# A change to a kernel

A Trainium2 kernel in raw Bass for eight cores. Each change is traced through the code before it is run; then its result is given, and at the end why.

## The inputs

From the reference program:

~~~python
D_MODEL = 2048
BATCH = 4
SEQ = 2048
DEPTH = 1
DEC_BATCH = 32
DEC_SEQ = 4
PAST_LEN = 8192
PAGE_SIZE = 128
HEAD_DIM = 128
HEADS_PER_GROUP = 4
DIL_GROUPS = ((128, 1), (512, 4), (2048, 16))
N_GROUPS = len(DIL_GROUPS)
N_HEADS = N_GROUPS * HEADS_PER_GROUP
ATT_WIDTH = N_HEADS * HEAD_DIM
ATT_OUT = HEADS_PER_GROUP * HEAD_DIM
SPAN = 128
ATT_SCALE = HEAD_DIM ** -0.5
ROT_DIM = HEAD_DIM // 4
ROPE_THETA = 500000.0
D_CONV = D_MODEL // 2
CONV_WIDTH = 31
FFN_HIDDEN = ((8 * D_MODEL + 3 * 256 - 1) // (3 * 256)) * 256
NORM_EPS = 1e-6
LN_EPS = 1e-5
IN_COLS = 2 * D_CONV + 3 * ATT_WIDTH + 2 * D_MODEL
kernel_name = "gated_conformer_dilated_swa_decoder_step"
def setup_inputs(seed: int = 0) -> dict:
    key = jax.random.key(seed)
    ks = iter(jax.random.split(key, 40))
    f32 = jnp.float32
    def nrm(shape, scale):
        return jax.random.normal(next(ks), shape, f32) * scale
    inp = {}
    inp['x_prompt'] = nrm((BATCH, SEQ, D_MODEL), 1.0)
    inp['x_sample'] = nrm((DEC_BATCH, DEC_SEQ, D_MODEL), 1.0)
    inp['state_conv'] = nrm((DEPTH, DEC_BATCH, CONV_WIDTH - 1, D_CONV), 1.0)
    for win, _ in DIL_GROUPS:
        wb = min(win, PAST_LEN)
        inp['cache_k_w%d' % win] = nrm((DEPTH, DEC_BATCH, wb, HEADS_PER_GROUP, HEAD_DIM), 1.0)
        inp['cache_v_w%d' % win] = nrm((DEPTH, DEC_BATCH, wb, HEADS_PER_GROUP, HEAD_DIM), 1.0)
    inp['g_mix'] = 1.0 + nrm((DEPTH, D_MODEL), 0.02)
    inp['w_in'] = nrm((DEPTH, D_MODEL, IN_COLS), D_MODEL ** -0.5)
    inp['b_glu'] = nrm((DEPTH, 2 * D_CONV), 0.02)
    inp['w_dw'] = nrm((DEPTH, CONV_WIDTH, D_CONV), CONV_WIDTH ** -0.5)
    inp['b_dw'] = nrm((DEPTH, D_CONV), 0.02)
    inp['ln_g'] = 1.0 + nrm((DEPTH, D_CONV), 0.02)
    inp['ln_b'] = nrm((DEPTH, D_CONV), 0.02)
    inp['w_pw'] = nrm((DEPTH, D_CONV, D_MODEL), D_CONV ** -0.5)
    inp['b_pw'] = nrm((DEPTH, D_MODEL), 0.02)
    inp['w_o_att'] = nrm((DEPTH, ATT_OUT, D_MODEL), ATT_OUT ** -0.5)
    inp['w_out'] = nrm((DEPTH, D_MODEL, D_MODEL), D_MODEL ** -0.5)
    inp['g_ffn'] = 1.0 + nrm((DEPTH, D_MODEL), 0.02)
    inp['w_gate'] = nrm((DEPTH, D_MODEL, FFN_HIDDEN), D_MODEL ** -0.5)
    inp['w_up'] = nrm((DEPTH, D_MODEL, FFN_HIDDEN), D_MODEL ** -0.5)
    inp['w_down'] = nrm((DEPTH, FFN_HIDDEN, D_MODEL), FFN_HIDDEN ** -0.5)
    inp['g_final'] = 1.0 + nrm((D_MODEL,), 0.02)
    return inp
~~~

## The kernel

This version passes the check below. Parts that the changes do not touch are left out, as marked.

~~~python
import contextlib
import numpy as np
import concourse.bass as bass
import concourse.mybir as mybir
from concourse.bass_utils import run_bass_kernel_spmd
F32 = mybir.dt.float32
BF16 = mybir.dt.bfloat16
AF = mybir.ActivationFunctionType
ALU = mybir.AluOpType
AX = mybir.AxisListType
D = 2048
KC = 16
# ... lines 13 to 30 left out
class Sched:
# ... lines 32 to 40 left out
        self.base = {}
# ... lines 42 to 52 left out
    def sbuf(self, name, off, words, dt=F32):
        assert 0 <= off and off + words <= NWORDS, (name, off, words)
        h = self.nc.alloc_sbuf_tensor_at(self.tag + name, [128, words if dt == F32 else 2 * words], dt,
                                         offset=SB_BASE + 4 * off, align_bytes=4)
        self.base[h.name] = off
        return h[:, :]
# ... lines 59 to 69 left out
        rowb = 1
# ... lines 71 to 73 left out
        p0, off = divmod(ap.offset, row)
# ... lines 75 to 100 left out
    def _wait(self, eng, sem, val):
# ... lines 102 to 107 left out
        self.q[eng].append(lambda e: e.wait_ge(s, val))
# ... lines 109 to 171 left out
    def op(self, eng, fn, *_):
        rec = _Rec()
        fn(rec)
        meth, a, kw = rec.call
        outs, ins = self._aps(rec.call)
        wr = [r for r in map(self.region, outs) if r]
        rd = [r for r in map(self.region, ins) if r]
        for sem, val in self._gather(rd, wr, [], []).items():
            self._wait(eng, sem, val)
        nm = 'p_' + eng
        self.cnt[nm] += 1
        s = self.sems[nm]
        self.q[eng].append(lambda e: getattr(e, meth)(*a, **kw).then_inc(s, 1))
        self._note((nm, self.cnt[nm]), eng, rd, wr, [], [], False)
    def dma(self, queue, out, in_, reads=(), writes=(), after=(), **kw):
        names, idx = self.rings[queue]
# ... lines 188 to 203 left out
        self.q[queue].append(lambda e: e.dma_start(out=out, in_=in_, **kw).then_inc(s, 16))
# ... lines 205 to 210 left out
def emit(nc, flag, second, first):
# ... lines 212 to 219 left out
    with nc.Block() as block:
        @block.tensor
        def _(e):
            both(e, 'pe')
        @block.scalar
        def _(e):
            both(e, 'act')
        @block.vector
        def _(e):
            both(e, 'dve')
        @block.gpsimd
        def _(e):
            both(e, 'pool')
        @block.sync
        def _(e):
            both(e, 'sp')
def v3(ap, a):
    return ap.rearrange("p (a b) -> p a b", a=a)
# ... lines 238 to 258 left out
CW = 232
HB = 1056 + 12288
def emit_role(nc, sems, PS, io, second):
    H = second
    SW = 0 if H else 32
    TOK = 1024 + SW
    HTW = 2048 if H else 1056
# ... lines 266 to 349 stand in the diff
            return
        kind, t = order[i]
# ... lines 352 to 354 left out
        else:
            src = io['xhalo' if kind == 'h' else 'xown']
# ... lines 357 to 365 left out
    lidx = {}
    for i, e_ in enumerate(ring):
        lidx[e_] = i
# ... lines 369 to 371 left out
    def wview(L):
        return v3(W[L % 3], 16)
    def load(L, parts=2, after=()):
# ... lines 375 to 378 left out
        if e_[0] in ('p', 'out'):
            src, c0 = (w_in, e_[1]) if e_[0] == 'p' else (io['w_out'], 512 * e_[1])
# ... lines 381 to 394 left out
    t_ = load(0, parts=4)
# ... lines 396 to 412 left out
    def setup_rest():
        S.op('dve', lambda e: e.tensor_copy(out=mb, in_=mst))
        S.op('dve', lambda e: e.memset(onesb, 1.0))
        for i in range(4):
            S.op('dve', lambda e: e.tensor_copy(out=idr[32 * i:32 * i + 32, :], in_=identf[32 * i:32 * i + 32, 32 * i:32 * i + 32]))
        for a in range(3):
            S.op('pe', lambda e: e.transpose(out=PS[3][:, a * 128:(a + 1) * 128], in_=vraw[:, a, :], identity=identf))
# ... lines 420 to 426 stand in the diff
        S.op('act', lambda e: e.activation(out=s_[2], in_=s_[1], func=AF.Exp, scale=-0.5))
        S.op('dve', lambda e: e.scalar_tensor_tensor(out=dst, in0=src, scalar=s_[2], in1=gbc0[0:np_, :], op0=ALU.mult, op1=ALU.mult))
        for j in range(i + 1, len(order)):
            if xslot[j] == xslot[i]:
                xload(j)
                break
    def T(i, half, bank):
        kind, t = order[i]
        np_ = 32 if kind == 's' else 128
        c0 = SC if kind == 's' else (128 * t if kind == 'h' else OWN + 128 * t)
# ... lines 437 to 443 stand in the diff
        else:
            S.op('dve', lambda e: e.tensor_copy(out=dst, in_=src_))
# ... lines 446 to 454 left out
    def rope(b, tb, dst, np_=128):
        i = rctr[0] % 2
        rctr[0] += 1
        a_, b_ = ra[i][0:np_], rb[i][0:np_]
        ps = PS[b][0:np_, :]
        ps3, d3 = v3(ps, 4), v3(dst, 4)
# ... lines 461 to 469 stand in the diff
        for h in range(4):
            S.op('pe', lambda e: e.transpose(out=bk[:, h * 128:(h + 1) * 128], in_=src[:, h * 128:(h + 1) * 128], identity=identb))
# ... lines 472 to 508 left out
    def q_pass(g, first, slot, pre=nothing):
        L = lidx[('p', O1 + 512 * g)]
        blks = blocks_of(0, H)
        off = len(blks) - 8
# ... lines 513 to 523 left out
    def k_pass(g, first, slot):
        L = lidx[('p', O2 + 512 * g)]
# ... lines 526 to 543 left out
    def v_pass(g, first, slot, mid=nothing):
        L = lidx[('p', O3 + 512 * g)]
# ... lines 546 to 587 left out
        for i, blk in enumerate(blks):
# ... lines 589 to 604 left out
                pv(i - 1)
            slot(i)
# ... lines 607 to 651 stand in the diff
            for a in range(8):
                for g in range(4):
                    S.op('pe', lambda e: e.matmul(PS[4 + hf][32 * g:32 * g + 32, :], lhsT=dgc[i_][:, 4 * a + g, :], rhs=U4[i_][:, g, a + 512 * hf:a + 512 * hf + 512], start=(a == 0), stop=(a == 7)))
            S.op('act', lambda e: e.activation(out=cT[:, n, 512 * hf:512 * hf + 512], in_=PS[4 + hf][:, :], func=AF.Identity, bias=vcol(R_BDW + n)))
    def stat_add(n):
# ... lines 657 to 660 left out
        S.op('dve', lambda e: e.tensor_tensor(out=ysum, in0=cT[:, 0, :] if n == 1 else ysum, in1=cT[:, n, :], op=ALU.add))
        S.op('dve', lambda e: e.tensor_tensor(out=ysq, in0=ysq, in1=sqt, op=ALU.add))
# ... lines 663 to 669 stand in the diff
        else:
            S.dma('sp', bass.AP(io['convs'].tensor, 26 * 1024 + 128 * n, [[30 * 1024, 8], [1024, 4], [1, 128]]), rb_)
    def conv_hist(n):
        c_ = uc[n % 2]
        for a in range(2):
            S.op('pe', lambda e: e.transpose(out=PS[6][:, 128 + 120 * a:248 + 120 * a], in_=straw[0:120, a, 128 * n:128 * n + 128], identity=identf[0:120, 0:120]))
        S.op('act', lambda e: e.copy(out=c_[:, :, 0:30], in_=PS[6][:, 128:368].rearrange("p (s r) -> p s r", r=30)))
        S.op('act', lambda e: e.copy(out=c_[:, :, 30:34], in_=u2[n % 2][:, 320:352].rearrange("p (s j) -> p s j", j=4)))
    def conv_sample(n):
        c_ = uc[n % 2]
# ... lines 680 to 684 left out
    def conv_all(n):
        conv(n)
        if not H:
            conv_sample(n)
        stat_add(n)
    def glu_start():
        S.dma('sp', wtap, io['wtap'])
        if not H:
            S.dma('sp', straw[0:120], io['state'].rearrange("(a p) c -> p a c", p=120))
        for i in range(2):
            S.op('dve', lambda e: e.memset(ubb[i][:, 1054:1056], 0.0))
# ... lines 696 to 701 stand in the diff
        for ph in range(4):
            L = lidx[('glu', ph)]
            wa, wb_ = hview(L, 0), hview(L, 1)
            def mm(ti, n4, which, bank):
                c0, nc_ = TGG[ti]
# ... lines 707 to 709 left out
            def ev(ti, n4, pa, pb_):
                c0, nc_ = TGG[ti]
# ... lines 712 to 715 left out
                dst = u2[n % 2][:, 0:nc_] if ti == 2 else ubb[n % 2][:, U0 + c0:U0 + c0 + nc_]
                S.op('dve', lambda e: e.scalar_tensor_tensor(out=dst, in0=PS[pa][:, 0:nc_], scalar=vcol(R_BGLU + n), in1=sg_, op0=ALU.add, op1=ALU.mult))
                if ti == 2:
                    last = nc_ if H else 320
# ... lines 720 to 731 stand in the diff
            if ph == 0:
                pre(0, 0)
# ... lines 734 to 742 left out
            for ti, n4 in seq:
# ... lines 744 to 751 left out
                ev(ti, n4, pa, pa + 1)
                if (ti, n4) in behind:
# ... lines 754 to 759 stand in the diff
        S.op('pe', lambda e: e.matmul(PS[b + 1][:, 0:w_], lhsT=onesf, rhs=ysq[:, c0:c0 + w_], start=True, stop=True))
    def stat_ev(ci, b):
        c0, w_ = TGN[ci]
        m_, v_, t_ = ysum[:, c0:c0 + w_], ysq[:, c0:c0 + w_], tt[0][:, 0:w_]
# ... lines 764 to 798 stand in the diff
            prot[0] += 1
            ws = [wview(lidx[('p', o_ + 512 * g)]) for o_ in (O1, O2, O3)]
# ... lines 801 to 813 left out
            S.dma('sp', bass.AP(sqd[g].tensor, 0, [[512, 8], [4096, 4], [1, 512]]), sqkv[0:32, :], writes=[('sq', g, 0)])
# ... lines 815 to 821 left out
        have = [False] * 3
        bat, kun = [], []
        for g in range(3):
# ... lines 825 to 828 left out
            for ss, ii in lst:
                bat.append((g, ss, ii))
                kun += [(len(bat) - 1, g, s, i, (s - ss[0]) if g == 0 else (i - ii[0])) for s in ss for i in ii]
# ... lines 832 to 839 stand in the diff
            return t[g][ss[0]].rearrange("(p q) c -> p q c", q=GROUPS[g][1])[:, ii[0]:ii[0] + 2, :]
        def kfetch():
            cur = kun[ks['do']][0] if ks['do'] < len(kun) else len(bat)
            while ks['load'] < len(bat) and ks['load'] <= cur + 2:
                g, ss, ii = bat[ks['load']]
                B_ = Kr[ks['load'] % 3]
                if ss is None:
                    if not have[g]:
                        return
                    S.dma('sp', B_[:, 0, :], bass.AP(sqd[g].tensor, 0, [[512, 32], [0, 4], [1, 512]]), reads=[('sq', g, 0)])
                    S.dma('sp', B_[:, 1, :], bass.AP(sqd[g].tensor, 32 * 512, [[0, 4], [512, 32], [1, 512]]), reads=[('sq', g, 1)])
                else:
# ... lines 852 to 864 stand in the diff
            S.op('act', lambda e: e.activation(out=PnA[:, g, :], in_=SnA[:, g, :], func=AF.Exp, scale=SCALE))
            if g == 0:
# ... lines 867 to 871 left out
            S.op('dve', lambda e: e.tensor_tensor(out=v3(PnX, 4), in0=mkap(PnA[:, g, 0:1], [[1, 4], [0, 32]]), in1=mkap(selT[:, 0:1], [[0, 4], [1, 32]]), op=ALU.mult))
            S.op('dve', lambda e: e.tensor_copy(out=PnXb[:, g, :], in_=PnX))
# ... lines 874 to 880 stand in the diff
                    return
                bi, g, s, i, sub = kun[ks['do']]
# ... lines 883 to 886 left out
                B_ = Kr[bi % 3]
                t_ = uP[ks['do'] % 2]
# ... lines 889 to 892 left out
                else:
                    bk = banks[ks['do'] % len(banks)]
                    r = 4 * s + i
                    S.op('pe', lambda e: e.matmul(PS[bk][:, :], lhsT=mkap(idr[0:96, r:r + 1], [[0, 128]]), rhs=q3[g][0:96, :], start=True, stop=True))
                    S.op('dve', lambda e: e.tensor_tensor(out=t_, in0=PS[bk][:, :], in1=B_[:, sub, :], op=ALU.mult))
# ... lines 898 to 936 stand in the diff
            S.op('dve', lambda e: e.tensor_scalar(out=rds, in0=PS[6][:, 0:128], scalar1=1e-38, scalar2=None, op0=ALU.max))
# ... lines 938 to 952 left out
            S.dma('act', d_, s_)
# ... lines 954 to 1027 stand in the diff
        for g in (1, 2):
            tail = q_pass(g, tail, nothing)
            tail = k_pass(g, tail, nothing)
            tail = v_pass(g, tail, nothing)
    else:
# ... lines 1033 to 1070 left out
        def slot_v(n):
            def f(i):
# ... lines 1073 to 1122 stand in the diff
        w2a, w2b = w2v[jh % 2]
        cs = slice(256 * jh, 256 * (jh + 1))
        S.dma('pool', w2a, io['w_pw'][:, cs].rearrange("(k p) n -> p k n", p=128))
        S.dma('pool', w2b, io['w_o'][:, cs].rearrange("(k p) n -> p k n", p=128))
    def tanhs(it):
        return dly[it % (ND + 1)]
    def gate(it):
        n, (c0, nc_) = its[it]
        wsl = slice((n % 2) * 128, (n % 2) * 128 + 128)
        for i in range(2):
            b = 2 * (it % 2) + i
            wg = hview(lidx[('gate', n // 2)], i)
            for k in range(KC):
                S.op('pe', lambda e: e.matmul(PS[b][:, 0:nc_], lhsT=wg[:, k, wsl], rhs=hT[:, k, OWN + c0:OWN + c0 + nc_], start=(k == 0), stop=(k == KC - 1)))
            S.op('act', lambda e: e.activation(out=tanhs(it)[i][:, 0:nc_], in_=PS[b][:, 0:nc_], func=AF.Tanh, scale=0.5))
        if it % PER == PER - 1:
            done(('gate', it // PER))
    def mix(it):
        n, (c0, nc_) = its[it]
# ... lines 1142 to 1156 left out
    if H:
# ... lines 1158 to 1166 left out
        prompt_norm(2)
        prompt_norm(3)
# ... lines 1169 to 1241 stand in the diff
        S.dma('sp', gbc, io['gb'][row:row + 1, :].partition_broadcast(128))
    def load_gs(row):
# ... lines 1244 to 1278 left out
    def out_sample(p):
        bk = pctr[0] % 6
# ... lines 1281 to 1286 left out
    def T5(t):
        for half_ in range(2):
            bk = psb(6 + half_)
            for c in range(8):
                cc = 8 * half_ + c
                S.op('pe', lambda e: e.transpose(out=bk[:, c * 128:(c + 1) * 128], in_=hb5[t % 2][:, cc * 128:(cc + 1) * 128], identity=identb))
            dst, src_ = hfT[:, 8 * half_:8 * half_ + 8, 128 * t:128 * (t + 1)], v3(bk, 8)
# ... lines 1294 to 1298 left out
        bk = psb(6)
# ... lines 1300 to 1306 left out
        dst = HW[hctr[0] % 8].rearrange("p (k n) -> p k n", k=kc)
# ... lines 1308 to 1339 left out
        c0, nc_ = TGN[ci]
# ... lines 1341 to 1368 left out
        bk = 4 + itd[0] % 4
# ... lines 1370 to 1377 left out
    for i, (n4, ci) in enumerate(order_gu):
# ... lines 1379 to 1388 left out
    for hs in range(NHS):
        last = hs == NHS - 1
# ... lines 1391 to 1432 left out
    S.drain('sp')
    return S
def build_program():
    nc = bass.Bass("TRN2", target_bir_lowering=False)
    def din(name, shape, dt=F32):
        return nc.dram_tensor(name, list(shape), dt, kind="ExternalInput").ap()
    def dout(name, shape):
        return nc.dram_tensor(name, list(shape), F32, kind="ExternalOutput").ap()
    io = {}
# ... lines 1442 to 1445 left out
        io[name] = din(name, shape)
# ... lines 1447 to 1461 left out
    io['dnd'] = nc.dram_tensor("dnd", [4, 1024], F32).ap()
    io['sqd'] = [nc.dram_tensor("sqkv%d" % g, [96, 512], F32).ap() for g in range(3)]
    with contextlib.ExitStack() as st:
        sems = {nm: st.enter_context(nc.semaphore(nm)) for nm in Sched.names()}
        PS = [st.enter_context(nc.psum_tensor("ps%d" % i, [128, 512], F32)) for i in range(8)]
        out = []
        for second in (True, False):
            io['tab'] = [tabs[g][:, 0:64 * len(blocks_of(g, second))] for g in range(3)]
            out.append(emit_role(nc, sems, PS, io, second))
# ... lines 1471 to 1485 left out
    cst = np.zeros((128, CW), np.float32)
# ... lines 1487 to 1505 left out
    b, half = c // 2, c % 2
# ... lines 1507 to 1555 left out
        b, half = c // 2, c % 2
# ... lines 1557 to 1589 left out
~~~

## The check

Each version is built for the chip and then run in the instruction-level simulator with its race detector on. The run must end, and the outputs must be finite and agree with the reference within bounds. A version can fail by a data race, a semaphore race, a deadlock, NaN or inf, wrong values, a read of memory that it has not written, or a refusal by the build. The simulator fills memory that was never written with NaN and refuses most reads of bytes that still belong to an earlier tile.

## Change 1, to the kernel above

~~~diff
--- before.py
+++ after.py
@@ -266,84 +266,86 @@
     OWN = 1024 if H else 0
     SC = 1024
     TGN = [(0, 512), (512, 512)] if H else [(0, 352), (352, 352), (704, 352)]
-    TGG = [(0, 352), (352, 352), (704, 350)] if H else TGN
+    TGG = [(0, 286), (286, 384), (670, 384)] if H else TGN
     NC_ = len(TGN)
     S = Sched(nc, sems, PS, 'b' if H else 'a')
     def psb(i):
         return PS[i][:, :].bitcast(BF16)
-    def af(off, n):
-        return S.sbuf('t%d' % len(S.base), off, n)
-    def ab(off, nw):
-        return S.sbuf('t%d' % len(S.base), off, nw, BF16)
+    def af(off, n, name='t'):
+        return S.sbuf(name, off, n)
+    def ab(off, nw, name='t'):
+        return S.sbuf(name, off, nw, BF16)
     o = 0
-    cst = af(0, CW); o += CW
+    cst = af(0, CW, 'cst'); o += CW
     identf, selT = cst[:, 0:128], cst[:, 128:160]
     smask, mnew = cst[:, 160:168], cst[:, 164:166]
     tabS = cst[:, 168:232]
-    identb = ab(o, 64); o += 64
-    onesf = af(o, 128); o += 128
-    onesb = ab(o, 16); o += 16
-    mb = v3(ab(o, 192), 3); o += 192
-    vecT = af(o, 384); o += 384
-    stats = af(o, 16); o += 16
-    idr = ab(o, 16); o += 16
+    identb = ab(o, 64, 'identb'); o += 64
+    onesf = af(o, 128, 'onesf'); o += 128
+    onesb = ab(o, 16, 'onesb'); o += 16
+    mb = v3(ab(o, 192, 'mb'), 3); o += 192
+    vecT = af(o, 384, 'vecT'); o += 384
+    stats = af(o, 16, 'stats'); o += 16
+    idr = ab(o, 16, 'idr'); o += 16
     assert o <= 1056
     eps_norm, eps_ln = stats[:, 12:13], stats[:, 13:14]
     W0_ = 1056
-    W = [ab(W0_ + 4096 * i, 4096) for i in range(3)]
+    W = [ab(W0_ + 4096 * i, 4096, 'W') for i in range(3)]
     H_ = HB
-    hT = v3(ab(H_, 8 * HTW), 16)
+    hT = v3(ab(H_, 8 * HTW, 'hT'), 16)
     X = H_ + 8448
     P = H_ + (16384 if H else 17152)
     R_BGLU, R_BDW, R_LNG, R_LNB, R_BPW, R_WDW = 16, 32, 40, 48, 56, 128
     def vcol(row):
         return vecT[:, row:row + 1]
     ALN = 12288 if H else 12544
-    cT = v3(ab(P + ALN, 4 * TOK), 8)
+    cT = v3(ab(P + ALN, 4 * TOK, 'cT'), 8)
     OT = ALN + 4 * TOK
-    oT = v3(ab(P + OT, 2 * TOK), 4)
-    num = v3(af(P, 4096), 4)
-    den = af(P + 4096, 1024)
+    oT = v3(ab(P + OT, 2 * TOK, 'oT'), 4)
+    num = v3(af(P, 4096, 'num'), 4)
+    den = af(P + 4096, 1024, 'den')
     o = 5120
     nkb = 16 if H else 8
-    kT = [v3(ab(P + o + 256 * i, 256), 4) for i in range(nkb)]; o += 256 * nkb
-    vb = [ab(P + o + 256 * i, 256) for i in range(3)]; o += 768
-    qb = [ab(P + o + 256 * i, 256) for i in range(2)]; o += 512
-    ra = [v3(af(P + o + 128 * i, 128), 4) for i in range(2)]; o += 256
-    rb = [v3(af(P + o + 128 * i, 128), 4) for i in range(2)]; o += 256
-    pT = [[ab(P + o + 512 * i + 256 * j, 256) for j in range(2)] for i in range(2)]; o += 1024
+    kT = [v3(ab(P + o + 256 * i, 256, 'kT'), 4) for i in range(nkb)]; o += 256 * nkb
+    vb = [ab(P + o + 256 * i, 256, 'vb') for i in range(3)]; o += 768
+    qb = [ab(P + o + 256 * i, 256, 'qb') for i in range(2)]; o += 512
+    ra = [v3(af(P + o + 128 * i, 128, 'ra'), 4) for i in range(2)]; o += 256
+    rb = [v3(af(P + o + 128 * i, 128, 'rb'), 4) for i in range(2)]; o += 256
+    pT = [[ab(P + o + 512 * i + 256 * j, 256, 'pT') for j in range(2)] for i in range(2)]; o += 1024
     ntab = [len(blocks_of(g, H)) for g in range(3)]
     if H:
-        qT = v3(ab(P + 16384, 2048), 4)
+        qT = v3(ab(P + 16384, 2048, 'qT'), 4)
         t0 = P + 18432
-        ost = [af(P + 20800 + 512 * i, 512) for i in range(4)]
+        ost = [af(P + 20800 + 512 * i, 512, 'ost') for i in range(4)]
     else:
-        ost = [af(P + o + 512 * i, 512) for i in range(4)]; o += 2048
+        ost = [af(P + o + 512 * i, 512, 'ost') for i in range(4)]; o += 2048
         assert o <= 12544
         t0 = P + 12544
-        qT = v3(ab(P + OT + 2112, 2048), 4)
+        qT = v3(ab(P + OT + 2112, 2048, 'qT'), 4)
     tab = []
     for g in range(3):
-        tab.append(v3(af(t0, 64 * ntab[g]), ntab[g]))
+        tab.append(v3(af(t0, 64 * ntab[g], 'tab'), ntab[g]))
         t0 += 64 * ntab[g]
     if H:
-        xb = [af(P + f, 2048) for f in (16384, 18432, 4096, 6144)]
-        hb = [ab(P + 8224 + 1024 * i, 1024) for i in range(2)]
-        gbc0 = af(P + 20480, 2048)
-        grow = af(P, 2048)[0:1, :]
-        vraw = v3(af(P + 2048, 384), 3)
-        mst = v3(af(P + 2432, 384), 3)
+        xb = [af(P + f, 2048, 'xb') for f in (16384, 18432, 4096, 6144)]
+        hb = [ab(P + f, 1024, 'hb') for f in (8224, 9248, 12288, 13312)]
+        gbc0 = af(P + 20480, 2048, 'gbc0')
+        grow = af(P, 2048, 'grow')[0:1, :]
+        vraw = v3(af(P + 2048, 384, 'vraw'), 3)
+        mst = v3(af(P + 2432, 384, 'mst'), 3)
         order = [('h', 7)] + [('o', t) for t in range(8)] + [('h', t) for t in range(6, -1, -1)]
         xslot = [i % 4 if i < 9 else (i - 8) % 2 for i in range(16)]
+        hslot = [i % 4 if i < 9 else i % 2 for i in range(16)]
     else:
-        xb = [af(P + f, 2048) for f in (0, 2048, 4096)] + [af(X, 2048)]
-        hb = [ab(X + 2048 + 1024 * i, 1024) for i in range(2)]
-        gbc0 = af(X + 4096, 2048)
-        grow = af(X + 6144, 2048)[0:1, :]
-        vraw = v3(af(P + 8960, 384), 3)
-        mst = v3(af(P + 9344, 384), 3)
+        xb = [af(P + f, 2048, 'xb') for f in (0, 2048, 4096)] + [af(X, 2048, 'xb')]
+        hb = [ab(X + 2048 + 1024 * i, 1024, 'hb') for i in range(2)]
+        gbc0 = af(X + 4096, 2048, 'gbc0')
+        grow = af(X + 6144, 2048, 'grow')[0:1, :]
+        vraw = v3(af(P + 8960, 384, 'vraw'), 3)
+        mst = v3(af(P + 9344, 384, 'mst'), 3)
         order = [('o', t) for t in range(8)] + [('s', 0)]
         xslot = [i % 4 for i in range(9)]
+        hslot = [i % 2 for i in range(9)]
     xtok, wtok = {}, {}
     def xload(i):
         if i >= len(order):
@@ -420,7 +422,7 @@
         S.op('act', lambda e: e.copy(out=vecT, in_=PS[3][:, 0:384]))
     def norm(i):
         np_ = 32 if order[i][0] == 's' else 128
-        src, dst = xb[xslot[i]][0:np_, :], hb[i % 2][0:np_, :]
+        src, dst = xb[xslot[i]][0:np_, :], hb[hslot[i]][0:np_, :]
         s_ = [stats[0:np_, 3 * (i % 2) + j:3 * (i % 2) + j + 1] for j in range(3)]
         S.op('act', lambda e: e.activation(out=dst, in_=src, func=AF.Square, accum_out=s_[0]))
         S.op('act', lambda e: e.activation(out=s_[1], in_=s_[0], func=AF.Ln, scale=1.0 / D, bias=eps_norm[0:np_, :]))
@@ -437,7 +439,7 @@
         bk = psb(bank)
         for c in range(8):
             cc = 8 * half + c
-            S.op('pe', lambda e: e.transpose(out=bk[:, c * 128:c * 128 + np_], in_=hb[i % 2][0:np_, cc * 128:(cc + 1) * 128], identity=identb[0:np_, 0:np_]))
+            S.op('pe', lambda e: e.transpose(out=bk[:, c * 128:c * 128 + np_], in_=hb[hslot[i]][0:np_, cc * 128:(cc + 1) * 128], identity=identb[0:np_, 0:np_]))
         dst, src_ = hT[:, 8 * half:8 * half + 8, c0:c0 + np_], v3(bk, 8)[:, :, 0:np_]
         if half:
             S.op('act', lambda e: e.copy(out=dst, in_=src_))
@@ -461,9 +463,9 @@
         cc = mkap(tb[:, 0:32], [[0, 4], [1, 32]])
         ss = mkap(tb[:, 32:64], [[0, 4], [16, 2], [1, 16]])
         sw = mkap(PS[b][0:np_, 16:32], [[128, 4], [-16, 2], [1, 16]])
-        S.op('act', lambda e: e.copy(out=d3[:, :, 32:128], in_=ps3[:, :, 32:128]))
         S.op('dve', lambda e: e.tensor_tensor(out=a_, in0=ps3[:, :, 0:32], in1=cc, op=ALU.mult))
         S.op('dve', lambda e: e.tensor_tensor(out=mkap(b_[:, 0, 0:1], [[32, 4], [16, 2], [1, 16]]), in0=sw, in1=ss, op=ALU.mult))
+        S.op('act', lambda e: e.copy(out=d3[:, :, 32:128], in_=ps3[:, :, 32:128]))
         S.op('dve', lambda e: e.tensor_tensor(out=d3[:, :, 0:32], in0=a_, in1=b_, op=ALU.add))
     def TT(src, dst):
         bk = psb(3)
@@ -607,45 +609,46 @@
         done(('p', O3 + 512 * g))
         return lambda: pv(n_ - 1)
     if H:
-        ysum, ysq, sqt = af(P, TOK), af(P + 1024, TOK), af(P + 2048, TOK)
-        tt = [af(P + 2048 + 512 * i, 512) for i in range(2)]
-        dgc = [ab(P + 3072 + 512 * i, 512).rearrange("p (q c) -> p q c", c=32) for i in range(2)]
+        ysum, ysq, sqt = af(P, TOK, 'ysum'), af(P + 1024, TOK, 'ysq'), af(P + 2048, TOK, 'sqt')
+        tt = [af(P + 2048 + 1024 * i, 1024, 'tt') for i in range(2)]
+        dgc = [ab(P + 3072 + 512 * i, 512, 'dgc').rearrange("p (q c) -> p q c", c=32) for i in range(2)]
         u4o, rdo = 4096, 5120
-        u2 = [af(P + 10272 + 352 * i, 352) for i in range(2)]
-        ubb = [ab(P + 11008 + 528 * i, 528) for i in range(2)]
-        wtap = v3(af(P + 22528, 256), 8)
-        rowb = [af(P + 22784 + 128 * i, 128) for i in range(2)]
+        u2 = [af(P + 10272 + 384 * i, 384, 'u2') for i in range(2)]
+        ubb = [ab(P + 11040 + 528 * i, 528, 'ubb') for i in range(2)]
+        wtap = v3(af(P + 22528, 256, 'wtap'), 8)
+        rowb = [af(P + 22784 + 128 * i, 128, 'rowb') for i in range(2)]
     else:
         u4o, rdo = 0, 6176
-        straw = v3(af(P + 4128, 2048), 2)
-        ysum, ysq, sqt = af(P + 6176, TOK), af(P + 7232, TOK), af(P + 8288, TOK)
-        tt = [af(P + 8288 + 352 * i, 352) for i in range(2)]
-        dgc = [ab(P + 9344 + 512 * i, 512).rearrange("p (q c) -> p q c", c=32) for i in range(2)]
-        ubb = [ab(P + 10368 + 528 * i, 528) for i in range(2)]
-        cpr = af(P + 11424, 992)
+        straw = v3(af(P + 4128, 2048, 'straw'), 2)
+        ysum, ysq, sqt = af(P + 6176, TOK, 'ysum'), af(P + 7232, TOK, 'ysq'), af(P + 8288, TOK, 'sqt')
+        tt = [af(P + 8288 + 352 * i, 352, 'tt') for i in range(2)]
+        dgc = [ab(P + 9344 + 512 * i, 512, 'dgc').rearrange("p (q c) -> p q c", c=32) for i in range(2)]
+        ubb = [ab(P + 10368 + 528 * i, 528, 'ubb') for i in range(2)]
+        cpr = af(P + 11424, 992, 'cpr')
         u_ = OT + 2112
-        u2 = [af(P + u_ + 352 * i, 352) for i in range(2)]
-        uc = [v3(af(P + u_ + 704 + 272 * i, 272), 8) for i in range(2)]
-        wtap = v3(af(P + u_ + 1248, 256), 8)
-        ysf = af(P + u_ + 1760, 32)
-        rowb = [af(P + u_ + 1504 + 128 * i, 128) for i in range(2)]
-    U4 = [v3(ab(P + u4o + 2064 * i, 2064), 4) for i in range(2)]
-    sg = [af(P + ALN + 2 * TOK + TOK + (TOK // 2) * i, 352) for i in range(2)]
-    rdb = [af(P + rdo + 1024 * i, 1024) for i in range(2)]
+        u2 = [af(P + u_ + 352 * i, 352, 'u2') for i in range(2)]
+        uc = [v3(af(P + u_ + 704 + 272 * i, 272, 'uc'), 8) for i in range(2)]
+        wtap = v3(af(P + u_ + 1248, 256, 'wtap'), 8)
+        ysf = af(P + u_ + 1760, 32, 'ysf')
+        rowb = [af(P + u_ + 1504 + 128 * i, 128, 'rowb') for i in range(2)]
+    U4 = [v3(ab(P + u4o + 2064 * i, 2064, 'U4'), 4) for i in range(2)]
+    sg = [af(P + ALN + 2 * TOK + TOK + (TOK // 2) * i, 384, 'sg') for i in range(2)]
+    rdb = [af(P + f, 1024, 'rdb') for f in ((5120, 6144, 7168, 11264) if H else (ALN, ALN + 1024, ALN + 2048, 8288))]
     def prompt_recip():
         S.op('act', lambda e: e.activation(out=den, in_=den, func=AF.Ln))
         S.op('act', lambda e: e.activation(out=den, in_=den, func=AF.Exp, scale=-1.0))
         for h in range(4):
             S.dma('sp', io['dnd'][h:h + 1, :], den[32 * h:32 * h + 1, :], writes=[('dn', h)])
+        for h in range(4):
+            S.dma('sp', rdb[h], io['dnd'][h:h + 1, :].partition_broadcast(128), reads=[('dn', h)])
     def prompt_norm(h):
-        S.dma('sp', rdb[h % 2], io['dnd'][h:h + 1, :].partition_broadcast(128), reads=[('dn', h)])
-        S.op('dve', lambda e: e.tensor_tensor(out=oT[:, h, 0:1024], in0=rdb[h % 2], in1=num[:, h, :], op=ALU.mult))
+        S.op('dve', lambda e: e.tensor_tensor(out=oT[:, h, 0:1024], in0=rdb[h], in1=num[:, h, :], op=ALU.mult))
     def conv_in(n):
         i_ = n % 2
         S.op('dve', lambda e: e.tensor_tensor(out=dgc[i_], in0=mkap(idr, [[0, 32], [1, 32]]), in1=mkap(wtap[:, n, 0:1], [[1, 32], [0, 32]]), op=ALU.mult))
         for g in range(4):
             for i in range(4):
-                S.dma('sp', U4[i_][32 * i:32 * i + 32, g, :], ubb[i_][32 * g:32 * g + 32, 8 * i:8 * i + 1032])
+                S.dma('act' if n >= 6 and not H and i % 2 else 'sp', U4[i_][32 * i:32 * i + 32, g, :], ubb[i_][32 * g:32 * g + 32, 8 * i:8 * i + 1032])
     def conv(n):
         i_ = n % 2
         for hf in range(2):
@@ -663,7 +666,7 @@
     NR = 30 if H else 32
     def rows_out(n):
         rb_ = rowb[n % 2][0:NR, :]
-        S.op('pe', lambda e: e.transpose(out=PS[6][0:NR, 0:128], in_=u2[n % 2][:, 320:320 + NR], identity=identf))
+        S.op('pe', lambda e: e.transpose(out=PS[6][0:NR, 0:128], in_=u2[n % 2][:, TGG[2][1] - NR:TGG[2][1]], identity=identf))
         S.op('act', lambda e: e.copy(out=rb_, in_=PS[6][0:NR, 0:128]))
         if H:
             S.dma('sp', io['convp'][:, 128 * n:128 * n + 128], rb_)
@@ -696,6 +699,12 @@
             if not H:
                 S.op('dve', lambda e: e.memset(ubb[i][:, 0:30], 0.0))
     gctr = [0]
+    later = []
+    def flush():
+        some = bool(later)
+        while later:
+            later.pop(0)()
+        return some
     def glu(pre, mid, slot, half):
         GC = OWN - 30 if H else 0
         U0 = 0 if H else 30
@@ -720,12 +729,12 @@
                     S.op('act', lambda e: e.copy(out=ubb[n % 2][:, U0 + c0:U0 + c0 + last], in_=u2[n % 2][:, 0:last]))
                     conv_in(n)
                     if not H:
-                        conv_hist(n)
-                    rows_out(n)
-            nmajor = ph == 3 and not H
+                        later.append(lambda: conv_hist(n))
+                    later.append(lambda: rows_out(n))
+            nmajor = ph == 3
             if nmajor:
                 seq = [(ti, n4) for n4 in range(2) for ti in range(3)]
-                before, behind = {}, {(0, 0): 4, (0, 1): 5}
+                before, behind = {(2, 1): 6}, {(0, 0): 4, (0, 1): 5}
             else:
                 seq = [(ti, n4) for ti in range(3) for n4 in range(2)]
                 before, behind = ({(2, 1): 2 * ph - 1}, {(1, 1): 2 * ph - 2}) if ph else ({}, {})
@@ -754,6 +763,7 @@
                     conv_all(behind[(ti, n4)])
                 slot(ph, ti, n4)
             done(('glu', ph))
+            if not H: print('glu',ph,ks,vs)
     def stat_mm(ci, b):
         c0, w_ = TGN[ci]
         S.op('pe', lambda e: e.matmul(PS[b][:, 0:w_], lhsT=onesf, rhs=ysum[:, c0:c0 + w_], start=True, stop=True))
@@ -764,35 +774,36 @@
         S.op('dve', lambda e: e.tensor_scalar(out=m_, in0=PS[b][:, 0:w_], scalar1=1.0 / 1024, scalar2=None, op0=ALU.mult))
         S.op('dve', lambda e: e.tensor_tensor(out=t_, in0=m_, in1=m_, op=ALU.mult))
         S.op('dve', lambda e: e.scalar_tensor_tensor(out=v_, in0=PS[b + 1][:, 0:w_], scalar=1.0 / 1024, in1=t_, op0=ALU.mult, op1=ALU.subtract))
-    def ln_rstd():
-        S.op('act', lambda e: e.activation(out=ysq, in_=ysq, func=AF.Ln, bias=eps_ln))
-        S.op('act', lambda e: e.activation(out=ysq, in_=ysq, func=AF.Exp, scale=-0.5))
+    def ln_rstd(c0=0, w_=TOK):
+        v_ = ysq[:, c0:c0 + w_]
+        S.op('act', lambda e: e.activation(out=v_, in_=v_, func=AF.Ln, bias=eps_ln))
+        S.op('act', lambda e: e.activation(out=v_, in_=v_, func=AF.Exp, scale=-0.5))
     lctr = [0]
+    def ln_unit(n, c0, w_):
+        t_ = tt[lctr[0] % 2][:, 0:w_]
+        lctr[0] += 1
+        y_ = cT[:, n, c0:c0 + w_]
+        S.op('dve', lambda e: e.tensor_tensor(out=t_, in0=y_, in1=ysum[:, c0:c0 + w_], op=ALU.subtract))
+        S.op('dve', lambda e: e.tensor_tensor(out=t_, in0=t_, in1=ysq[:, c0:c0 + w_], op=ALU.mult))
+        return lambda: S.op('act', lambda e: e.activation(out=y_, in_=t_, func=AF.Silu, scale=vcol(R_LNG + n), bias=vcol(R_LNB + n)))
     def ln_apply(ci, ns):
-        c0, w_ = TGN[ci]
         for n in ns:
-            t_ = tt[lctr[0] % 2][:, 0:w_]
-            lctr[0] += 1
-            y_ = cT[:, n, c0:c0 + w_]
-            S.op('dve', lambda e: e.tensor_tensor(out=t_, in0=y_, in1=ysum[:, c0:c0 + w_], op=ALU.subtract))
-            S.op('dve', lambda e: e.tensor_tensor(out=t_, in0=t_, in1=ysq[:, c0:c0 + w_], op=ALU.mult))
-            S.op('act', lambda e: e.activation(out=y_, in_=t_, func=AF.Silu, scale=vcol(R_LNG + n), bias=vcol(R_LNB + n)))
+            ln_unit(n, TGN[ci][0], TGN[ci][1])()
     if not H:
-        Kr = [v3(af(X + 1024 * i, 1024), 2) for i in range(3)]
-        uP = [af(X + 3072 + 512 * i, 512) for i in range(2)]
-        q3 = [ab(X + 4096 + 256 * i, 256) for i in range(3)]
-        qlow = [ab(X + 3584 + 256 * i, 256) for i in range(2)]
-        sqkv = af(X + 4864, 512)
-        Vr = [v3(af(X + 5632 + 1024 * i, 1024), 2) for i in range(2)]
-        Vb = [v3(ab(X + 7680 + 512 * i, 512), 2) for i in range(2)]
+        Kr = [v3(af(X + 1024 * i, 1024, 'Kr'), 2) for i in range(3)]
+        uP = [af(X + 3072 + 512 * i, 512, 'uP') for i in range(2)]
+        q3 = [ab(X + 4096 + 256 * i, 256, 'q3') for i in range(3)]
+        qlow = [ab(X + 3584 + 256 * i, 256, 'qlow') for i in range(2)]
+        sqkv = af(X + 4864, 512, 'sqkv')
+        Vb = [v3(ab(X + 5632 + 512 * i, 512, 'Vb'), 2) for i in range(6)]
         so = P + 20956
-        ScA, PcA = v3(af(so, 384), 3), v3(af(so + 384, 384), 3)
-        PcB = v3(ab(so + 768, 192), 3)
-        SnA, PnA = v3(af(so + 960, 12), 3), v3(af(so + 972, 12), 3)
-        PnX = af(so + 984, 128)
-        PnXb = v3(ab(so + 1112, 192), 3)
-        PcSum, rds = af(so + 1304, 128), af(so + 1432, 128)
-        zb = ab(so + 1560, 64)
+        ScA, PcA = v3(af(so, 384, 'ScA'), 3), v3(af(so + 384, 384, 'PcA'), 3)
+        PcB = v3(ab(so + 768, 192, 'PcB'), 3)
+        SnA, PnA = v3(af(so + 960, 12, 'SnA'), 3), v3(af(so + 972, 12, 'PnA'), 3)
+        PnX = af(so + 984, 128, 'PnX')
+        PnXb = v3(ab(so + 1112, 192, 'PnXb'), 3)
+        PcSum, rds = af(so + 1304, 128, 'PcSum'), af(so + 1432, 128, 'rds')
+        zb = ab(so + 1560, 64, 'zb')
         ck, cv, sqd = io['ck'], io['cv'], io['sqd']
         def snew(g):
             b = prot[0] % 3
@@ -832,8 +843,8 @@
             bat.append((g, None, None))
             kun.append((len(bat) - 1, g, None, None, 0))
         ks = {'load': 0, 'do': 0}
-        vs = {'load': 0, 'cast': 0, 'mm': 0}
-        edone = [False] * 3
+        vs = {'load': 0, 'mm': 0, 'slot': 0}
+        edone = [None] * 3
         def cache_src(t, g, ss, ii):
             if g == 0:
                 return t[0][ss[0]:ss[0] + 2].rearrange("s p c -> p s c")
@@ -852,13 +863,13 @@
                     S.dma('sp', B_, cache_src(ck, g, ss, ii))
                 ks['load'] += 1
         def vfetch():
-            while vs['load'] < len(bat) and vs['load'] <= vs['cast'] + 1 and have[bat[vs['load']][0]]:
+            while vs['load'] < len(bat) and vs['load'] <= vs['mm'] + 5 and have[bat[vs['load']][0]]:
                 g, ss, ii = bat[vs['load']]
-                B_ = Vr[vs['load'] % 2]
+                B_ = Vb[vs['load'] % 6]
                 if ss is None:
-                    S.dma('sp', B_[:, 0, :], bass.AP(sqd[g].tensor, 64 * 512, [[0, 4], [512, 32], [1, 512]]), reads=[('sq', g, 2)])
+                    S.dma('pool', B_[:, 0, :], bass.AP(sqd[g].tensor, 64 * 512, [[0, 4], [512, 32], [1, 512]]), reads=[('sq', g, 2)])
                 else:
-                    S.dma('sp', B_, cache_src(cv, g, ss, ii))
+                    S.dma('pool', B_, cache_src(cv, g, ss, ii))
                 vs['load'] += 1
         def exps(g):
             S.op('act', lambda e: e.activation(out=PcA[:, g, :], in_=ScA[:, g, :], func=AF.Exp, scale=SCALE))
@@ -874,7 +885,7 @@
             S.op('dve', lambda e: e.tensor_tensor(out=PcSum, in0=PcA[:, g, :] if g == 0 else PcSum, in1=PnX, op=ALU.add))
             if g:
                 S.op('dve', lambda e: e.tensor_tensor(out=PcSum, in0=PcSum, in1=PcA[:, g, :], op=ALU.add))
-            edone[g] = True
+            edone[g] = vs['slot']
         def kunits(n, banks):
             for _ in range(n):
                 if ks['do'] >= len(kun):
@@ -898,39 +909,34 @@
                     S.op('dve', lambda e: e.tensor_reduce(out=ScA[:, g, r:r + 97:32], in_=v3(t_, 4), axis=AX.X, op=ALU.add))
                 ks['do'] += 1
                 kfetch()
-        def vunits(n=1):
+        def vunits(n=1, lag=3):
+            vs['slot'] += 1
             for _ in range(n):
-                while vs['mm'] < vs['cast']:
-                    g, ss, ii = bat[vs['mm']]
-                    V_ = Vb[vs['mm'] % 2]
-                    last = vs['mm'] == len(bat) - 1
-                    if vs['mm'] == 0:
-                        S.op('dve', lambda e: e.memset(zb, 0.0))
-                        S.op('pe', lambda e: e.matmul(PS[7][:, 0:128], lhsT=identb, rhs=zb, start=True, stop=False))
-                    for h in range(4):
-                        hs = slice(128 * h, 128 * h + 128)
-                        if ss is None:
-                            S.op('pe', lambda e: e.matmul(PS[7][:, 32 * h:32 * h + 32], lhsT=V_[:, 0, hs], rhs=PnXb[:, g, 32 * h:32 * h + 32], start=False, stop=(last and h == 3)))
-                        elif g == 0:
-                            for a, s in enumerate(ss):
-                                c_ = slice(32 * h + 4 * s, 32 * h + 4 * s + 4)
-                                S.op('pe', lambda e: e.matmul(PS[7][:, c_], lhsT=V_[:, a, hs], rhs=PcB[:, 0, c_], start=False, stop=False))
-                        else:
-                            for a, i in enumerate(ii):
-                                c_ = slice(32 * h + 4 * ss[0] + i, 32 * h + 4 * ss[0] + i + 1)
-                                S.op('pe', lambda e: e.matmul(PS[7][:, c_], lhsT=V_[:, a, hs], rhs=PcB[:, g, c_], start=False, stop=False))
-                    vs['mm'] += 1
-                if vs['cast'] < len(bat) and edone[bat[vs['cast']][0]]:
-                    vfetch()
-                    j = vs['cast']
-                    if j >= vs['load']:
-                        return
-                    if bat[j][1] is None:
-                        S.op('act', lambda e: e.copy(out=Vb[j % 2][:, 0, :], in_=Vr[j % 2][:, 0, :]))
+                if vs['mm'] >= len(bat):
+                    return
+                g, ss, ii = bat[vs['mm']]
+                if edone[g] is None or vs['slot'] < edone[g] + lag:
+                    return
+                vfetch()
+                V_ = Vb[vs['mm'] % 6]
+                last = vs['mm'] == len(bat) - 1
+                if vs['mm'] == 0:
+                    S.op('dve', lambda e: e.memset(zb, 0.0))
+                    S.op('pe', lambda e: e.matmul(PS[7][:, 0:128], lhsT=identb, rhs=zb, start=True, stop=False))
+                for h in range(4):
+                    hs = slice(128 * h, 128 * h + 128)
+                    if ss is None:
+                        S.op('pe', lambda e: e.matmul(PS[7][:, 32 * h:32 * h + 32], lhsT=V_[:, 0, hs], rhs=PnXb[:, g, 32 * h:32 * h + 32], start=False, stop=(last and h == 3)))
+                    elif g == 0:
+                        for a, s in enumerate(ss):
+                            c_ = slice(32 * h + 4 * s, 32 * h + 4 * s + 4)
+                            S.op('pe', lambda e: e.matmul(PS[7][:, c_], lhsT=V_[:, a, hs], rhs=PcB[:, 0, c_], start=False, stop=False))
                     else:
-                        S.op('act', lambda e: e.copy(out=Vb[j % 2], in_=Vr[j % 2]))
-                    vs['cast'] += 1
-                    vfetch()
+                        for a, i in enumerate(ii):
+                            c_ = slice(32 * h + 4 * ss[0] + i, 32 * h + 4 * ss[0] + i + 1)
+                            S.op('pe', lambda e: e.matmul(PS[7][:, c_], lhsT=V_[:, a, hs], rhs=PcB[:, g, c_], start=False, stop=False))
+                vs['mm'] += 1
+                vfetch()
         def sample_out():
             assert vs['mm'] == len(bat)
             S.op('pe', lambda e: e.matmul(PS[6][:, 0:128], lhsT=onesf, rhs=PcSum, start=True, stop=True))
@@ -954,74 +960,76 @@
     if H:
         norm(0)
         norm(1)
-        load(1, after=[xtok[5]])
         T(0, 0, 4)
         T(0, 1, 5)
         norm(2)
         T(1, 0, 6)
         T(1, 1, 7)
-        norm(3)
+        load(1, after=[xtok[6]])
         T(2, 0, 4)
         T(2, 1, 5)
-        setup_rest()
-        T(3, 0, 6)
-        T(3, 1, 7)
-        glu_start()
         halo = [9]
-        def hnorm():
-            if halo[0] < 16:
-                i = halo[0]
+        hold = []
+        def tr(*idx):
+            for i in idx:
+                T(i, 0, 6)
+                T(i, 1, 7)
+        def mid():
+            setup_rest()
+            glu_start()
+            for i in (3, 4, 5):
                 norm(i)
-                T(i, 0, 7)
-                T(i, 1, 7)
-                halo[0] += 1
-        def mid():
-            norm(4)
-            norm(5)
         def pre(ph, ti):
             if ph == 0 and ti == 1:
-                T(4, 0, 6)
-                T(4, 1, 7)
-                norm(6)
-                T(5, 0, 6)
-                T(5, 1, 7)
-                T(6, 0, 6)
-                T(6, 1, 7)
+                tr(3, 4, 5)
+            if ph == 0 and ti == 2:
+                tr(6, 7, 8)
+        def half(ph, ti, n4):
+            if ph == 0 and ti == 1 and n4 == 0:
+                for i in (6, 7, 8):
+                    norm(i)
                 load(2, after=[xtok[9]])
-            if ph == 0 and ti == 2:
-                T(7, 0, 6)
-                T(7, 1, 7)
-                T(8, 0, 6)
-                T(8, 1, 7)
-        def half(ph, ti, n4):
-            if ph == 0 and ti == 1:
-                norm(7 if n4 == 0 else 8)
+            flush()
         def slot(ph, ti, n4):
-            if ph == 0 and ti == 0:
-                pass
-            if ph in (1, 2, 3) and n4 == 0 and ti < 2:
-                hnorm()
-            if ph == 3 and ti == 2 and n4 == 0:
-                hnorm()
-            if ph == 3 and ti == 2 and n4 == 1:
+            if ph in (1, 2) or (ph == 0 and (ti, n4) == (2, 1)):
+                if n4:
+                    if halo[0] < 16:
+                        norm(halo[0])
+                        hold.append(halo[0])
+                        halo[0] += 1
+                elif hold:
+                    tr(hold.pop(0))
+            if (ph, ti, n4) == (3, 0, 0):
+                for i in hold:
+                    tr(i)
+            if (ph, ti, n4) == (3, 1, 1):
                 for g in range(3):
                     tab_load(g)
         glu(pre, mid, slot, half)
         assert halo[0] == 16
+        silu = []
+        def ln_slot(n):
+            if n < 8:
+                f = ln_unit(n, 0, 1024)
+            while silu:
+                silu.pop()()
+            if n < 8:
+                silu.append(f)
         def slot_q0(j):
+            if j == 0:
+                flush()
             if j == 3:
-                conv_all(6)
+                conv_all(7)
             if j == 5:
-                conv_all(7)
-            if j == 7:
                 stat_mm(0, 6)
                 stat_mm(1, 4)
                 stat_ev(0, 6)
                 stat_ev(1, 4)
                 ln_rstd()
+            if j > 5:
+                ln_slot(j - 6)
         def slot_k0(i):
-            if i < 8:
-                ln_apply(i // 4, range(2 * (i % 4), 2 * (i % 4) + 2))
+            ln_slot(i + 2)
         tail = q_pass(0, nothing, slot_q0)
         tail = k_pass(0, tail, slot_k0)
         tail = v_pass(0, tail, nothing)
@@ -1073,50 +1081,64 @@
                 kunits(n, (2,))
                 vunits()
             return f
+        pr = lambda w: print(w, ks, vs, [sum(1 for u in kun if u[1]<=g) for g in range(3)])
         tail = k_pass(0, tail, slot_k(0, (1, 1)))
+        pr('k0')
         tail = v_pass(0, tail, slot_v(1), lambda i: kunits(1, (2,)))
+        pr('v_pass(0')
         tail = q_pass(1, tail, slot_q(1, (1, 2)))
+        pr('q_pass(1')
         tail = k_pass(1, tail, slot_k(1, (1, 2)))
+        pr('k_pass(1')
         tail = v_pass(1, tail, slot_v(1))
+        pr('v_pass(1')
         tail = q_pass(2, tail, slot_q(2, (1, 2)))
+        pr('q_pass(2')
         tail = k_pass(2, tail, slot_k(2, (1, 2)))
+        pr('k_pass(2')
         tail = v_pass(2, tail, slot_v(1))
+        pr('v_pass(2')
         def mid():
             tail()
             prompt_recip()
             glu_start()
         def half(ph, ti, n4):
+            if flush():
+                return
             if (ph, ti, n4) != (0, 1, 0):
                 kunits(1, (6,))
+            if ph >= 2 and n4 == 0:
+                vunits()
         pn = [0]
         def slot(ph, ti, n4):
-            if pn[0] < 4:
-                prompt_norm(pn[0])
-                pn[0] += 1
-            kunits(1 if (ti, n4) in ((0, 0), (1, 0), (2, 1)) else 0, (6,))
+            if (ph, ti, n4) in ((0, 1, 1), (0, 2, 0)):
+                for _ in range(3 if n4 else 1):
+                    prompt_norm(pn[0])
+                    pn[0] += 1
+            kunits(1, (6,))
             vunits()
         glu(nothing, mid, slot, half)
         assert ks['do'] == len(kun)
     MO = 8192 if H else 8448
-    mixT = v3(ab(P, MO), 16)
+    mixT = v3(ab(P, MO, 'mixT'), 16)
     FW4 = P + MO
     w2o = FW4 if H else FW4 + 1024
     if H:
-        hz = [af(H_ + 1024 * k, 512) for k in range(16)]
+        hz = [af(H_ + 1024 * k, 512, 'hz') for k in range(16)]
         ND = 3
         dly = [(hz[2 * i], hz[2 * i + 1]) for i in range(ND + 1)]
         pwb, t2b = hz[12:14], hz[14:16]
         its = [(n, c) for n in range(16) for c in TGN]
     else:
-        ND = 8
+        ND = 7
         m_o = P + OT + 2112
-        dly = [(af(o_, 352), af(o_ + 352, 352)) for o_ in [X + 704 * i for i in range(8)] + [m_o]]
-        pwb, t2b = [[af(m_o + 704 * j + 352 * i, 352) for i in range(2)] for j in (1, 2)]
+        dly = [(af(o_, 352, 'dly'), af(o_ + 352, 352, 'dly')) for o_ in [X + 704 * i for i in range(8)] + [m_o]]
+        pwb, t2b = [[af(m_o + 704 * j + 352 * i, 352, 'pwb') for i in range(2)] for j in (1, 2)]
         its = [(2 * jh + n, c) for jh in range(8) for c in TGN for n in range(2)]
     NI = len(its)
     PER = NI // 8
     def w2_views(jh):
-        b_ = ab(w2o + 1536 * (jh % 2), 1536)
+        b_ = ab(w2o + 1536 * (jh % 2), 1536, 'b')
         return b_[:, 0:2048].rearrange("p (k n) -> p k n", k=8), b_[:, 2048:3072].rearrange("p (k n) -> p k n", k=4)
     w2v = [w2_views(i) for i in range(2)]
     def w2_load(jh):
@@ -1169,73 +1191,70 @@
     else:
         vunits()
         gate(0)
+        flush()
         vunits()
-        conv_all(6)
         gate(1)
+        conv_all(7)
+        w2_load(0)
+        w2_load(1)
         vunits()
         gate(2)
         vunits()
-        conv_all(7)
-        w2_load(0)
-        w2_load(1)
         gate(3)
-        stat_mm(0, 4)
-        stat_ev(0, 4)
-        stat_mm(1, 4)
-        stat_ev(1, 4)
+        for ci in range(3):
+            stat_mm(ci, 4)
+            stat_ev(ci, 4)
+            ln_rstd(*TGN[ci])
+            if ci == 0:
+                ln_apply(0, range(0, 2))
         vunits()
-        stat_mm(2, 4)
-        stat_ev(2, 4)
-        ln_rstd()
-        ln_apply(0, range(0, 3))
         gate(4)
         vunits()
-        ln_apply(0, range(3, 6))
+        ln_apply(0, range(2, 5))
         gate(5)
-        vunits()
-        ln_apply(0, range(6, 8))
-        gate(6)
-        vunits()
-        ln_apply(1, range(0, 3))
+        print('g5',vs)
         while vs['mm'] < len(bat):
             vunits()
-        gate(7)
+        ln_apply(0, range(5, 8))
+        print('g6',vs)
+        gate(6)
         sample_out()
-        ln_apply(1, range(3, 6))
+        ln_apply(1, range(0, 3))
     for it in range(NI):
         if it + ND < NI:
             gate(it + ND)
         if not H and it == 0:
-            ln_apply(1, range(6, 8))
-            ln_apply(2, range(0, 2))
+            ln_apply(1, range(3, 5))
         if not H and it == 1:
-            ln_apply(2, range(2, 5))
+            ln_apply(1, range(5, 8))
         if not H and it == 2:
-            ln_apply(2, range(5, 8))
+            ln_apply(2, range(0, 4))
+        if not H and it == 3:
+            ln_apply(2, range(4, 8))
         mix(it)
         if it % PER == PER // 2:
             copy_one()
     slots4 = [W0_ + 4096 * (lidx[('out', c)] % 3) for c in range(3)] + [FW4]
-    wo = [wview(lidx[('out', c)]) for c in range(3)] + [v3(ab(FW4, 4096), 16)]
+    wo = [wview(lidx[('out', c)]) for c in range(3)] + [v3(ab(FW4, 4096, 'wo'), 16)]
     S.dma('pool', wo[3], io['w_out'][:, 1536:2048].rearrange("(k p) n -> p k n", p=128))
-    HW = [ab(slots4[i // 2] + 2048 * (i % 2), 2048) for i in range(8)]
-    xacc = [af(H_ + 2048 * t, 2048) for t in range(8)]
+    HW = [ab(slots4[i // 2] + 2048 * (i % 2), 2048, 'HW') for i in range(8)]
+    xacc = [af(H_ + 2048 * t, 2048, 'xacc') for t in range(8)]
     o = P + MO + 4096
-    gbc = af(o, 2048); o += 2048
+    gbc = af(o, 2048, 'gbc'); o += 2048
     AQ = 2 * TOK
-    aq = [ab(o + AQ * i, AQ).rearrange("p (k n) -> p k n", k=4) for i in range(2)]
-    hb5 = [ab(o + AQ + 1024 * i, 1024) for i in range(2)]
+    aq = [ab(o + AQ * i, AQ, 'aq').rearrange("p (k n) -> p k n", k=4) for i in range(2)]
+    hb5 = [ab(o + AQ + 1024 * i, 1024, 'hb5') for i in range(2)]
     o += 2 * AQ
     SG = TGN[0][1]
-    sgb = [af(o + SG * i, SG) for i in range(2)]
+    sgb = [af(o + SG * i, SG, 'sgb') for i in range(2)]
     o += 2 * SG
-    junk = ab(o, 1024); o += 1024
-    stt = af(o, 64); o += 64
+    junk = ab(o, 1024, 'junk'); o += 1024
+    stt = af(o, 64, 'stt'); o += 64
     if not H:
-        bq = af(o, 128); o += 128
-        gs8 = af(o, 512); o += 512
-        xs8 = af(H_ + 16384, 512)
-        hs5 = ab(H_ + 16896, 256)
+        bq = af(o, 128, 'bq'); o += 128
+        gs8 = af(o, 512, 'gs8'); o += 512
+        xs8 = af(H_ + 16384, 512, 'xs8')
+        hs5 = ab(H_ + 16896, 256, 'hs5')
         S.dma('sp', bq, io['bq'])
     hfT = mixT
     def load_gbc(row):
~~~

### Trace

1. The diff in order.
- `TGG` for H becomes (0,286),(286,384),(670,384).
- `af`/`ab` take names, many of them repeated.
- H gets four `hb` slots through `hslot`.
- `rope` moves its ACT copy after two DVE ops.
- `u2`, `ubb`, `tt`, `sg` and `rdb` are resized or moved. The `rdb` loads move into `prompt_recip`.
- `conv_in` may use the ACT queue.
- `rows_out` and `conv_hist` are deferred through `later`.
- Phase 3 is n-major in both roles, with conv 6 inside it.
- `ln_unit` is split out.
- V tiles go by cast DMA on `pool` into six `Vb` slots.
- The H norm schedule, the non-H `half`/`slot`, ND=7 and the layer-norm order change. Prints are added.

2. Names. Do three tensors called `W` share one key in `base`? The code stores `self.base[h.name] = off`, keyed by the name the handle reports, not by the requested one. The allocator's treatment of a repeated name is not printed. No printed line shows a refusal or a shared key, so this stays a residual risk.

3. H token ranges. GC = 1024-30 = 994.
- ti 0 reads hT columns 994..1279: h7, own 0, own 1, which are T(0), T(1), T(2), all issued before `glu`.
- ti 1 reads 1280..1663: own 2..4, i = 3,4,5, from `tr(3, 4, 5)` in `pre(0,1)`.
- ti 2 reads 1664..2047: i = 6,7,8, from `pre(0,2)`.

The glu writes to `ubb` end at 670+384 = 1054, inside 1056. `rows_out` takes 354:384, which is glu columns 1024..1053, the last 30. Non-H takes 320:352 as before. Each width is at most 512 fp32, one bank.

4. H `hb` slots. norm(3,4,5) in `mid` use slots 3,0,1, and T(0..2) were issued earlier. norm(6,7,8) use 2,3,0 at half (0,1,0), after T(3..5) read 3,0,1. `hb[2]` and `hb[3]` lie at P+12288..14336, which is cT chunks 0..3. The first conv write is in phase 1, after T(8). `sg` begins at P+15360. From i = 9 the slots alternate 1,0. norm(9) is at (0,2,1); phases 1 and 2 give 10..15, so `halo` ends at 16. `hold` pops 9..14 on the n4=0 slots, and 15 goes at (3,0,0). The assertion holds.

5. H input slots and tokens. `xb[2]` and `xb[3]` at P+4096..8192 overlap U4. Their last readers, norm(6) and norm(7), precede `conv_in(0)` at ti 2. `xtok[6]` is set by norm(2), before `load(1)`. `xtok[9]` is set by norm(5), before `load(2)`. `setup_rest` runs in `mid`. The line that calls `mid` is left out, but non-H puts `tail` and `glu_start` there, and `vcol` is first read in `ev`.

6. Deferred work. The lambdas capture `n` local to one `ev` call. n=0 is queued at (2,0) and flushed at half (2,1). n=1 is flushed at the next phase's half (0,0). n=6 is flushed at half (3,0,1), before conv 6. n=7 is flushed after gate(0), before conv 7; in H, at `slot_q0(0)`. Could rope have clobbered H's `u2[1]` first? `u2[1]` is 10656..11040, and the columns read are 11010..11040. `ra`/`rb` end at 11008, and `pT` from 11008 belongs to the v pass. It closes by two words.

7. Conv 6 inside phase 3. Order is (0,0),(1,0),(2,0),(0,1),(1,1),(2,1). `conv_in(6)` is at ev (2,0), after conv(4) at (0,0). `conv_in(7)` is at ev (2,1), after conv(5) at (0,1). `sg[0]` lies in cT chunk 6 and `sg[1]` in chunk 7. Conv 6 writes chunk 6 before the last `ev`, the 24th. Index 23 taken mod 2 gives `sg[1]`, chunk 7, written only by conv 7 later. The line choosing `sg_` is left out; plain alternation closes it.

8. `rdb`. Non-H slots 0..2 end at ALN+3072, below `sg` at ALN+3168. Slot 3 is 8288..9312, whose `pT` and `rb` users precede it through `tail`. `prompt_norm` runs h=0,1,2 at (1,1) and h=3 at (2,0). By then `conv_in(0)` has issued DMAs into P+0..2064, while h=3 reads 3072..4096. `U4[1]` comes one `ev` later. This closes. In H, slot 3 at 11264 begins where the w2 buffers end (8192+3072).

9. V ring. X+5632+6*512 = X+8704 = P, an exact fit. `load <= mm + 5` makes load L follow the matmul of L-6: at mm=0, loads 0..5; after the first, load 6 into slot 0. `edone[g]` implies `have[g]`, so `vfetch` has loaded batch `mm` before it is read. The new DMA casts fp32 to bf16; the Trainium skill, on DMA, ties a cast to GpSimd issue, and the queue is `pool`. The `sq` read key is kept. The removed ACT cast takes only its own waits with it; the DMA now writes what PE reads. The `while` loop raises `slot` on each call, so lag 3 ends.

10. K units. Old glu calls were 21 in `half` and 11 in `slot`, 32. New: 23 slots, and 22-1-7 flushed = 14 in `half`, 37. `ks['do'] == len(kun)` still holds.

11. Non-H tail. ND=7 makes eight `dly` slots, ending at X+5632, just under `Vb`, so gates may run while V is pending. gate(8) reuses slot 0 after mix(0). Group 1 layer norm ends at it=1, before mix(2), its first use. Group 2 ends at it=3, before mix(4). `w2_load` covers 9472..12544, over `dgc`, `ubb` and `cpr`, and follows conv 7. Statistics are finished per column group before that group's `ln_apply`.

12. H layer norm. `tt[1]` covers `dgc`, last read by conv 7 at j=3. Units 0,1 run at j=6,7 and 2..7 at k slots 0..5. Slot 6 empties `silu`. Two `tt` slots suffice for a lag of one. `num` reuses `ysum` only in the v pass.

13. Waits. `op` gathers waits from regions already noted, so each instruction waits on earlier emitted ones, and moving V to `pool` creates no cycle. The reordered `rope` still passes PS[b] reads through `_gather`. Its body is left out, yet ACT and DVE shared that bank already. Queue `act` already carries DMAs. The prints read existing dictionaries.

14. Forecast: no fault is found. The riskiest new access is the conv 6 write over `sg[0]`, closed by alternation putting the last `ev` on `sg[1]`. The V ring is closed by `mm + 5`. Repeated tensor names remain the residual doubt. A pass is expected.

Verdict before the run: it passes the check (chance of passing: 82 in 100).

### Result

The version passed the check.

## Why change 1 passed

A near version read memory that it had not written, or went out of bounds:

~~~text
RuntimeError: Attempt to read data for sbuf tensor adgc_237 (id: 200) accessed memory that's potentially conflicting with
  - ab_307 (line 55, 
~~~

From that version to this one:

~~~diff
--- before.py
+++ after.py
@@ -1116,5 +1116,5 @@
                     prompt_norm(pn[0])
                     pn[0] += 1
-            kunits(1 if (ti, n4) in ((0, 0), (1, 0), (2, 1)) else 0, (6,))
+            kunits(1, (6,))
             vunits()
         glu(nothing, mid, slot, half)
@@ -1194,8 +1194,8 @@
         flush()
         vunits()
+        gate(1)
+        conv_all(7)
         w2_load(0)
         w2_load(1)
-        gate(1)
-        conv_all(7)
         vunits()
         gate(2)
~~~

The place that broke in the near version is the non-H tail, where the `w_pw`/`w_o` buffers share words with the convolution's scratch. `w2o = FW4 + 1024` is P+9472. The two 1536-word buffers cover P+9472..11008 and P+11008..12544. `dgc[0]` is P+9344..9856 and `dgc[1]` is P+9856..10368. `conv_all(7)` reads `dgc[1]`, which lies wholly inside the first buffer. `cpr`, at P+11424..12416, lies inside the second.

The passing version emits `conv_all(7)` and then `w2_load(0)`, `w2_load(1)`. `op` collects its waits through `_gather` before it notes its own access, and `dma`, whose middle lines are left out, is taken to do the same. The loads then come after the convolution's reads only because they are emitted later.

The near version emitted both loads first. The other hunk only changes how many K units `slot` runs inside `glu`, which is over before these loads, and touches neither `dgc` nor the `w_pw`/`w_o` buffers. No wait can then keep conv 7's `dgc` alive: a wait on the loads would only make the overwrite certain. The message fits: the tag `a` with `dgc` is `adgc_237`, and the tag with the name `'b'` from `w2_views` is `ab_307`, listed as the conflicting tensor. The listing is cut after that entry, so any further one is unknown.

The deciding rule is in the code and message: emission order fixes who owns aliased words.

On a chip. No chip run of this version is shown, and a pass in the simulator leaves that open.

The trace in hindsight. The forecast was right. Step 11 decided it: "`w2_load` covers 9472..12544, over `dgc`, `ubb` and `cpr`, and follows conv 7". The range recounts correctly. Step 14 instead ranked the conv 6 write over `sg[0]` as riskiest, but that place is not the one the near run exposed.

On the names doubt of step 2, the numbers appended in `adgc_237` and `ab_307` suggest that the handle's name is made unique, and the pass shows that the repeated names did no harm. Step 7 assumed the alternation of `sg_`, whose line is left out; step 13 leaned on the unprinted body of `_gather`. Step 10's comparison, 37 calls against 32, also recounts correctly.

To carry over. When a change moves prefetch loads earlier in a kernel with hand-placed aliased buffers, compute the word range of each load target and check that the last reader of every overlapped tensor is emitted before the load.
